# A change to a kernel

A Trainium2 kernel in raw Bass. Each change is traced through the code before it is run; then its result is given, and at the end why.

## The inputs

From the reference program:

~~~python
D_MODEL = 1024
BATCH = 1
SEQ = 512
DEPTH = 1
EPS = 1e-6
D_MIX = D_MODEL
GLA_HEADS = 4
GLA_DK = 64
GLA_DV = 128
GLA_WIDTH = GLA_HEADS * GLA_DV
GLA_QK_WIDTH = GLA_HEADS * GLA_DK
GLA_GATE_RANK = 16
GLA_GATE_NORMALIZER = 16.0
GLA_CHUNK = 64
SSD_HEADS = 8
SSD_HEAD_DIM = 64
SSD_WIDTH = SSD_HEADS * SSD_HEAD_DIM
SSD_GROUPS = 2
SSD_STATE = 64
SSD_CONV = 4
SSD_CHUNK = 128
SSD_BC_WIDTH = SSD_GROUPS * SSD_STATE
SSD_CONV_DIM = SSD_WIDTH + 2 * SSD_BC_WIDTH
IN_SIZES = (GLA_QK_WIDTH, GLA_QK_WIDTH, GLA_WIDTH, GLA_GATE_RANK, GLA_WIDTH,
            SSD_WIDTH, SSD_CONV_DIM, SSD_HEADS)
IN_TOTAL = (2 * GLA_QK_WIDTH + 2 * GLA_WIDTH + GLA_GATE_RANK
            + SSD_WIDTH + SSD_CONV_DIM + SSD_HEADS)
PEER_HEADS = 8
PEER_KEYS = 128
PEER_EXPERTS = PEER_KEYS * PEER_KEYS
PEER_TOPK = 16
PEER_DQ = 256
PEER_HALF = PEER_DQ // 2
PEER_BLOCK = 128
CHUNK = 64
D_CONV = 1024
CONV_WIDTH = 3
HEAD_DIM = 64
N_HEADS = 16
D_ATT = N_HEADS * HEAD_DIM
Q_BLOCK = 128
def setup_inputs(seed=0):
    out = dict(first_inputs(seed))
    for name, value in second_inputs(seed + 1).items():
        if name != "x":
            out[name + "_2"] = value
    return out
def setup_inputs(seed=0):
    import zlib
    import numpy as np
    out = dict(_drawn_inputs(seed))
    spreads = {}
    factors = {'conv_b_2': 4.179, 'norm_final_g_2': 2.887}
    for name, (base, spread) in spreads.items():
        noise = np.random.default_rng([zlib.crc32(name.encode()), seed]).standard_normal(out[name].shape)
        drawn = base * np.exp(spread * noise) if base else spread * noise
        out[name] = jnp.asarray(drawn.astype(out[name].dtype))
    for name, factor in factors.items():
        out[name] = (out[name] * factor).astype(out[name].dtype)
    return out
~~~

## The kernel

This version passes the check below. Parts that the changes do not touch are left out, as marked.

~~~python
from contextlib import ExitStack
import numpy as np
import concourse.bass as bass
from concourse import mybir
F32 = mybir.dt.float32
BF16 = mybir.dt.bfloat16
I32 = mybir.dt.int32
U32 = mybir.dt.uint32
ALU = mybir.AluOpType
ACT = mybir.ActivationFunctionType
AX_X = mybir.AxisListType.X
P = 128
T = 512
TB = T // P
D = 1024
KT = D // P
EPS = 1e-6
NEG = -1.0e30
LOWEST = -3.4e38
GH, GDK, GDV, GC = 4, 64, 128, 64
# ... lines 21 to 23 left out
SH, SP_, SG, SN, SCONV = 8, 64, 2, 64, 4
SJ = SH // SG
# ... lines 26 to 32 left out
EG, EPG, DE = 4, 8, 512
NE = EG * EPG
CAP = 64
PASSES = T // CAP
CW = 2048
RING = 4
# ... lines 39 to 49 left out
N_AO = KT
# ... lines 51 to 63 left out
C_AO = C_QC + N_QC
C_WO2 = C_AO + N_AO
C_MOE = C_WO2 + N_WO2
# ... lines 67 to 75 left out
SM_IN, SM_F, SM_R = 40, 16, EG + NE
O_IN, O_F, O_R = 0, KT * SM_IN, KT * (SM_IN + SM_F)
N_SPLIT = KT * (SM_IN + SM_F + SM_R)
O_G2 = N_SPLIT
N_SMALL = N_SPLIT + GQK
# ... lines 81 to 107 left out
ROWS = 8
# ... lines 109 to 118 left out
def build_program(nc, w_all, x_in, cols_in, small_in, rows_in, out):
    ctx = ExitStack()
    with ctx:
        def sb(name, shape, dt=F32):
            return ctx.enter_context(nc.sbuf_tensor(name, shape, dt))
        def sem(name):
            return ctx.enter_context(nc.semaphore(name))
# ... lines 126 to 128 left out
        res = sb("res", [P, TB, D])
        a_hi = sb("a_hi", [P, KT, T], BF16)
        a_lo = sb("a_lo", [P, KT, T], BF16)
        xn = sb("xn", [P, TB, D])
        cols = sb("cols", [P, N_COLS])
        small_hi = sb("small_hi", [P, N_SPLIT], BF16)
        small_lo = sb("small_lo", [P, N_SPLIT], BF16)
        ident = sb("ident", [P, P])
        ident_b = sb("ident_b", [P, P], BF16)
        tri_le = sb("tri_le", [P, P])
# ... lines 139 to 142 left out
        ones = sb("ones", [P, P])
# ... lines 144 to 147 left out
        sd = sb("sd", [P, 16])
        rstd = sb("rstd", [P, 16])
        ARENA = 19712
        arena = sb("arena", [P, ARENA])
        ps = ctx.enter_context(nc.psum_tensor("ps", [P, 8, 512], F32))
        def col(name, i=0, n=1):
            return cols[:, _cols[name] + i:_cols[name] + i + n]
        def view(at, *shape, dt=F32):
            n = int(np.prod(shape)) * (2 if dt == BF16 else 4) // 4
            assert at + n <= ARENA, (at, n)
            v = arena[:, at:at + n]
            if dt != F32:
                v = v.bitcast(dt)
            names = "abcd"[:len(shape)]
            return v.rearrange(f"p ({' '.join(names)}) -> p {' '.join(names)}",
                               **{c: s for c, s in zip(names, shape)}) if len(shape) > 1 else v
# ... lines 164 to 174 left out
        small = view(o, N_SMALL); k_endT = view(o, 2, TB, P); s_ssd = view(o, TB, SJ * SP_); o += 2 * T
# ... lines 176 to 238 left out
        iota_f = sb("iota_f", [P, P])
        iota_b = sb("iota_b", [P, P], BF16)
        tok_i = sb("tok_i", [P, TB], I32)
        tok_f = sb("tok_f", [P, TB])
# ... lines 243 to 249 left out
        m_split = view(4096, KT, 2, T, dt=BF16)
# ... lines 251 to 265 left out
        n_cum = view(13312, T)
# ... lines 267 to 272 stand in the diff
        o = 0
        sil = view(o, DE); o += DE
        hid_f = view(o, DE); o += DE
        hidT = view(o, DE // P, 2, CAP, dt=BF16); o += DE // P * CAP
        y_st = view(o, 2, D); o += 2 * D
# ... lines 278 to 284 stand in the diff
        g_num = view(o, TB); o += TB
        g_one = view(o, TB, EG); o += TB * EG
        le_all = view(o, TB, EG, EPG); o += TB * NE
        le_sel = view(o, TB, EPG); o += TB * EPG
        e_max = view(o, TB, 8); o += TB * 8
        e_idx = view(o, TB, 8, dt=U32); o += TB * 8
        e_num = view(o, 2, TB); o += 2 * TB
        e_of = view(o, 2, TB); o += 2 * TB
        r_exp = view(o, TB, EG + 1); o += TB * (EG + 1)
        g_sum = view(o, TB); o += TB
# ... lines 295 to 301 stand in the diff
        blk_u = view(o, 2, 2, TB, dt=U32); o += 4 * TB
        blk_f = view(o, 2, 2, TB); o += 4 * TB
        e_blk = view(o, 2, TB); o += 2 * TB
        to_y = view(o, 2, TB, dt=I32); o += 2 * TB
# ... lines 306 to 309 left out
        n_rows = view(o, 1); o += 1
        n_rows_i = view(o, 1, dt=I32); o += 1
        row_i = view(o, NE + 1, dt=I32); o += NE + 1
        row_n = view(o, NE); o += NE
# ... lines 314 to 319 stand in the diff
        x_dram = nc.dram_tensor("x_dram", (T, 2 * D), BF16, kind="Internal").ap()
        y_dram = nc.dram_tensor("y_dram", (PASSES * NE, CAP, D), F32, kind="Internal").ap()
        row = sb("row", [P, 2, D])
# ... lines 323 to 329 left out
        tok_half, tok_done, tok_out = sem("tok_half"), sem("tok_done"), sem("tok_out")
        cols_ld, small_ld = sem("cols_ld"), sem("small_ld")
# ... lines 332 to 338 stand in the diff
        sm_done, sm_out = sem("sm_done"), sem("sm_out")
# ... lines 340 to 349 left out
        row_ld, row_used = [sem(f"row_ld{b}") for b in range(2)], sem("row_used")
# ... lines 351 to 372 left out
        pk_hi, pk_lo, x_st = sem("pk_hi"), sem("pk_lo"), sem("x_st")
        rt_mm, rt_x, rt_e, rt_pick, rt_rank, rt_dest = (sem(n) for n in ("rt_mm", "rt_x", "rt_e", "rt_pick", "rt_rank", "rt_dest"))
        rt_all = sem("rt_all")
        rt_tok, rt_sum, rt_row = sem("rt_tok"), sem("rt_sum"), sem("rt_row")
        xe_ld = [sem(f"xe_ld{p}") for p in range(2)]
        xe_tp, xe_done = sem("xe_tp"), sem("xe_done")
        moe_ld = w_ld + [sem(f"moe_ld{s}") for s in range(RING, MOE_RING // 2)]
        moe_mm = sem("moe_mm")
        sil_done, hid_mul, hid_hi, hid_lo, hid_tp = (sem(n) for n in ("sil_done", "hid_mul", "hid_hi", "hid_lo", "hid_tp"))
        y_low, y_out = sem("y_low"), sem("y_out")
# ... lines 383 to 391 left out
        G_P1, G_WOUT, G_V2, G_WO2 = 0, 3, 5, 7
# ... lines 393 to 413 left out
        pairs_of = lambda r, i, c: r * (NE // 2) + i + c // 2
        def moe_loads(r, i, pair):
            before = C_MOE // RING if pair < RING else 0
# ... lines 417 to 420 left out
        def every_expert(first, step, last, looped=NE - 2):
# ... lines 422 to 428 left out
        def more_passes(eng, one_pass, gather=None):
# ... lines 430 to 453 left out
        def _(sp):
            for tb in range(TB):
                sp.dma_start(res[:, tb, :], x_in[tb * P:(tb + 1) * P, :]).then_inc(x_ld[tb], 16)
            sp.dma_start(cols[:, :], cols_in).then_inc(cols_ld, 16)
            for n in range(RING):
# ... lines 459 to 464 stand in the diff
                    sp.dma_start(w_st[:, s, :], w_all[i * RING + s]).then_inc(w_ld[s], 16)
            def one_pass(eng, r):
                for s in range(MOE_RING):
                    if s < RING:
                        sp.wait_ge(w_lo_done, C_MOE + r * PASS + (s + 1 - RING))
                    elif not isinstance(r, int):
                        sp.wait_ge(w_lo_done, C_MOE + r * PASS + (s + 1 - MOE_RING))
                    elif s < RING + ARENA_SLOTS:
                        sp.wait_ge(mix_lo, KT)
                    elif s < MOE_RING - 2:
# ... lines 475 to 482 stand in the diff
                        sp.wait_ge(w_lo_done, C_MOE + r * PASS + i * MOE_RING + (s + 1 - MOE_RING))
                        if s % 2 == 0:
                            pair = (s // 2 - 2) % (MOE_RING // 2)
                            sp.wait_ge(moe_ld[pair], moe_loads(r, i if s >= 4 else i - 1, pair))
                        sp.dma_start(moe_st[s], w_all[C_MOE + i * MOE_RING + s]).then_inc(moe_ld[s // 2], 16)
# ... lines 488 to 494 left out
        def _(pool):
# ... lines 496 to 573 left out
            load_row(4)
# ... lines 575 to 587 stand in the diff
                                        bass.IndirectOffsetOnAxis(ap=rows[0:CAP, p:p + 1], axis=0),
                                        bounds_check=T - 1, oob_is_err=False).then_inc(xe_ld[p], 16)
            def next_rows(i, c):
                pool.tensor_tensor(idx[0:CAP, c % 2:c % 2 + 1], row_i[0:CAP, bass.ds(2 * i + c, 1)], zero_i[0:CAP, 0:1], ALU.add)
            def gather_next(r, i, c):
                pool.wait_ge(xe_tp, 2 * moe(r, i, c) + 2)
                next_rows(i, c + 1)
                gather(c % 2)
                pool.drain()
            def store(r, i, c):
                pool.wait_ge(y_out, moe(r, i, c) + 2)
                pool.dma_start(y_dram[moe(r, i, c)], y_st[0:CAP, c % 2, :]).then_inc(y_stored[c % 2], 16)
            pool.memset(row_i[:, NE:NE + 1], 0)
# ... lines 601 to 607 stand in the diff
                    pool.drain()
                    gather(0)
                    gather(1)
# ... lines 611 to 617 stand in the diff
            def last(r):
# ... lines 619 to 621 left out
                for p in range(2):
                    pool.wait_ge(y_stored[p], 16 * (pairs_of(r, 0, NE) + 1))
# ... lines 624 to 632 left out
        def _(pe):
# ... lines 634 to 639 left out
            def feature_tile(f, n, half, r_hi, r_lo, bank=None, cols=slice(0, T), done=True):
# ... lines 641 to 644 left out
                for kt in range(KT):
                    w = slice(half * D + kt * P, half * D + (kt + 1) * P)
                    last = mm3(dst, w_hi[:, n % RING, w], w_lo[:, n % RING, w], r_hi[:, kt, cols], r_lo[:, kt, cols],
# ... lines 648 to 654 stand in the diff
                        chunk(n + part)
                    for k in range(4):
                        kt = part * 4 + k
                        w = slice(k * 512, (k + 1) * 512)
# ... lines 659 to 668 stand in the diff
                        pe.wait_ge(split, before + (part + 1) * KT // 2)
# ... lines 670 to 868 left out
            def turn(use, tb, bank=0):
                transpose_rows(use, groups=range(2 * tb, 2 * tb + 2), bank=bank)
# ... lines 871 to 1011 left out
            for u in range(len(UNITS) + 3):
                if u < len(UNITS):
# ... lines 1014 to 1021 left out
                    bank = score_bank[u % 3]
# ... lines 1023 to 1057 left out
            for j in range(KT):
# ... lines 1059 to 1061 left out
                if j >= 2:
# ... lines 1063 to 1104 stand in the diff
                        kt, w = part * 4 + j, slice(j * DE, (j + 1) * DE)
                        if within and kt == KT // 2:
                            pe.wait_ge(hid_mul, moe(r, i, c))
                        last = mm3(ps[0:CAP, bank, :], xeT[:, c % 2, 0, kt, :], xeT[:, c % 2, 1, kt, :],
                                   w_hi[:, (k + part) % RING, w], w_lo[:, (k + part) % RING, w], kt == 0, kt == KT - 1)
# ... lines 1110 to 1122 stand in the diff
                last.then_inc(hid_tp, 1)
            def down_both(k, part, j, half):
                f, w = part * 2 + j, slice(j * D + half * 512, j * D + (half + 1) * 512)
# ... lines 1126 to 1130 left out
            def expert_down(r, i, c, k):
                pe.wait_ge(hid_lo, moe(r, i, c) + 1)
                pe.wait_ge(y_out, moe(r, i, c) + 1)
                for part in range(2):
                    chunk(C_MOE + r * PASS + 12 * i + (k + part))
                    for product in (down_both, down_rest) if part == 0 else (down_rest, down_both):
                        for j in range(2):
                            for half in range(2):
# ... lines 1139 to 1152 stand in the diff
                    expert_rows(r, i, c + 1)
                expert_down(r, i, c - 1, 6 * c)
                expert_up(r, i, c)
# ... lines 1156 to 1165 left out
        def _(act):
# ... lines 1167 to 1173 left out
            def ahead(n):
                while split[0] <= min(n + AHEAD, C_MOE - 1):
                    hi(split[0])
                    split[0] += 1
            def norm(use, tb, ready, count, src=None):
                act.wait_ge(ready, count)
                act.activation(xn[:, tb, :], res[:, tb, :] if src is None else src, ACT.Square, accum_out=ss[:, tb:tb + 1])
                act.drain()
                act.activation(sd[:, tb:tb + 1], ss[:, tb:tb + 1], ACT.Sqrt, scale=1.0 / D, bias=eps[:, :]).then_inc(sd_done, 1)
            def transposed(use, weight=None, dst=a_hi, blocks=range(TB), bank=0, banks=2):
                for n in range(2 * blocks[0], 2 * blocks[-1] + 2):
                    act.wait_ge(tp_done, KT * use + n + 1)
                    if weight is None:
                        act.activation(dst[:, (n % 2) * 4:(n % 2) * 4 + 4, (n // 2) * P:(n // 2 + 1) * P],
                                       ps[:, bank + n % banks, :].rearrange("p (k t) -> p k t", k=4), ACT.Copy).then_inc(tp_hi, 1)
                    else:
                        act.activation(dst[:, n, :], ps[:, bank + n % 2, :], ACT.Copy, scale=weight(n)).then_inc(tp_hi, 1)
            act.wait_ge(const_step, 1)
            act.activation(sd[:, 15:16], eps[:, :], ACT.Sqrt)
            for tb in range(TB):
                if tb == TB - 1:
                    transposed(0, blocks=[0], banks=4)
                norm(0, tb, x_ld[tb], 16)
            transposed(0, blocks=[1], banks=4)
# ... lines 1198 to 1204 stand in the diff
            for m in range(2 * N_P1F):
                ahead(C_P1F + m // 2)
                act.wait_ge(ft_done, F_P1 + m + 1)
                bank = ps[:, 4 + (F_P1 + m) % 4, :]
                if m < 4:
# ... lines 1210 to 1215 stand in the diff
                if m == 2:
# ... lines 1217 to 1451 left out
            for u, (h, qb) in enumerate(UNITS):
                n = (qb + 1) * P
                j, at = h // 2, u % 8
# ... lines 1455 to 1489 left out
            mix_high(KT - 1)
# ... lines 1491 to 1507 stand in the diff
            def silu(r, i, c, k):
                wait(act, hid_mul, moe(r, i, c))
                act.wait_ge(moe_mm, r * PASS + 12 * i + (k + 2 + RING))
                act.activation(sil[0:CAP, :], ps[0:CAP, 0, :], ACT.Silu).then_inc(sil_done, 1)
            def hidden_hi(r, i, c):
                act.wait_ge(hid_tp, moe(r, i, c) + 1)
                act.activation(hidT[:, :, 0, :], ps[:, 4, 0:DE // P * CAP].rearrange("p (f t) -> p f t", t=CAP), ACT.Copy).then_inc(hid_hi, 1)
            def outputs(r, i, c, k):
                act.wait_ge(moe_mm, r * PASS + 12 * i + (k + 2 + RING))
                act.wait_ge(y_stored[c % 2], 16 * (pairs_of(r, i, c) + 1))
                act.activation(y_st[0:CAP, c % 2, :].rearrange("p (b n) -> p b n", b=2), ps[CAP:2 * CAP, 2:4, :], ACT.Copy).then_inc(y_low, 1)
            def first(r):
# ... lines 1520 to 1531 stand in the diff
                hi_of(r, i, k + 3)
                hidden_hi(r, i, c - 1)
                hi_of(r, i, k + 4)
# ... lines 1535 to 1546 left out
                outputs(r, 0, NE - 1, PASS - 2)
# ... lines 1548 to 1560 stand in the diff
            def lo(n):
# ... lines 1562 to 1566 left out
            def ahead(n):
                while split[0] <= min(n + AHEAD, C_MOE - 1):
                    lo(split[0])
                    split[0] += 1
            def normalise(use, tb, dst=xn, done=xn_done, src=None, at=None):
                dve.wait_ge(sd_done, at or TB * use + tb + 1)
                dve.reciprocal(rstd[:, tb:tb + 1], sd[:, tb:tb + 1])
                dve.drain()
                if tb == 0:
                    dve.wait_ge(row_ld[use % 2], 16 * (use // 2 + 1))
                dve.scalar_tensor_tensor(dst[:, tb, :], res[:, tb, :] if src is None else src, rstd[:, tb:tb + 1], row[:, use % 2, :], ALU.mult, ALU.mult).then_inc(done, 1)
                if tb == TB - 1:
                    dve.drain().then_inc(row_used, 1)
            def transposed(use, weight=None, dst_hi=a_hi, dst_lo=a_lo, blocks=range(TB), bank=0, banks=2):
                for n in range(2 * blocks[0], 2 * blocks[-1] + 2):
                    dve.wait_ge(tp_hi, KT * use + n + 1)
                    if weight is None:
                        part = (slice(None), slice((n % 2) * 4, (n % 2) * 4 + 4), slice((n // 2) * P, (n // 2 + 1) * P))
                        dve.tensor_tensor(dst_lo[part], ps[:, bank + n % banks, :].rearrange("p (k t) -> p k t", k=4), dst_hi[part], ALU.subtract).then_inc(tp_lo, 1)
                    else:
                        dve.scalar_tensor_tensor(dst_lo[:, n, :], ps[:, bank + n % 2, :], weight(n), dst_hi[:, n, :],
                                                 ALU.mult, ALU.subtract).then_inc(tp_lo, 1)
# ... lines 1589 to 1596 left out
            for half in range(2):
                rows = slice(half * GC, (half + 1) * GC)
# ... lines 1599 to 1608 stand in the diff
                    for j in range(2):
# ... lines 1610 to 2012 left out
            for u in range(len(UNITS) + 3):
                if u < len(UNITS):
# ... lines 2015 to 2019 left out
                    j, at = h // 2, u % 8
# ... lines 2021 to 2052 left out
            for j in range(KT):
# ... lines 2054 to 2057 left out
                dve.drain()
                dve.tensor_tensor(mix_s[:, j % 2, :], prod_s[:, j % 2, :], m1[:, j, :], ALU.add).then_inc(mix_done, 1)
# ... lines 2060 to 2077 stand in the diff
                    dve.drain()
                for s in range(2):
                    dve.scalar_tensor_tensor(tok_now[:, s, :], blk_f[:, 0, s, :], now, tok_1[:, :], ALU.is_equal, ALU.mult)
                dve.drain()
                dve.tensor_tensor(tok_e.rearrange("p s t e -> p (s t) e"), e_one.rearrange("p s t e -> p (s t) e"),
                                  tok_now.rearrange("p s t -> p (s t)").unsqueeze(2).to_broadcast([P, 2 * TB, NE]), ALU.mult).then_inc(rt_tok, 1)
            def lo_of(r, i, k):
# ... lines 2085 to 2107 stand in the diff
            dve.tensor_reduce(le_sel, le_all.rearrange("p t g e -> p t e g"), AX_X, ALU.add)
            dve.drain()
            for tb in range(TB):
                dve.max(e_max[:, tb, :], le_sel[:, tb, :])
# ... lines 2112 to 2133 stand in the diff
            dve.tensor_reduce(rank_f, e_rank, AX_X, ALU.add)
# ... lines 2135 to 2140 left out
            dve.tensor_copy(blk_f, blk_u)
            dve.memset(now, 0.0)
            dve.drain()
# ... lines 2144 to 2164 stand in the diff
                dve.tensor_tensor(y, ps[0:CAP, 2:4, :], y, ALU.add).then_inc(y_out, 1)
            def hidden(r, i, c, k):
                dve.wait_ge(sil_done, moe(r, i, c) + 1)
                dve.wait_ge(moe_mm, r * PASS + 12 * i + (k + 2 + RING))
                dve.tensor_tensor(hid_f[0:CAP, :], sil[0:CAP, :], ps[0:CAP, 1, :], ALU.mult).then_inc(hid_mul, 1)
# ... lines 2170 to 2172 left out
            def first(r):
# ... lines 2174 to 2178 left out
                dve.scalar_tensor_tensor(row_i[0:CAP, 0:NE], ps[0:CAP, 5, 0:NE], -1.0, row_n[0:CAP, :], ALU.add, ALU.add).then_inc(rt_row, 1)
# ... lines 2180 to 2187 stand in the diff
            def step(r, i, c, more=True):
# ... lines 2189 to 2227 left out
def _rows(v, at=0):
# ... lines 2229 to 2266 left out
    router = np.concatenate([a["w_router_group_2"], a["w_router_expert_2"].transpose(1, 0, 2).reshape(D, NE)], 1)
# ... lines 2268 to 2270 left out
    small = np.concatenate([by_part(small_in), by_part(fl), by_part(router), gate2], 1)
# ... lines 2272 to 2292 left out
~~~

## The check

Each version is built for the chip and then run in the instruction-level simulator with its race detector on. The run must end, and the outputs must be finite and agree with the reference within bounds. A version can fail by a data race, a semaphore race, a deadlock, NaN or inf, wrong values, a read of memory that it has not written, or a refusal by the build. The simulator fills memory that was never written with NaN and refuses most reads of bytes that still belong to an earlier tile. The race detector takes semaphore waits and drains, with what follows from them, as order. Queue order serves between TensorE's matmuls and transposes, except in the row-tile case below; on another engine it does not order a compute instruction's write after an earlier compute instruction's read, whatever the distance. It also counts as data races, when nothing orders them, two engines on one PSUM bank and 32-partition quadrant, reads included; two matmuls from different row tiles of one tiling mode into one bank and quadrant; and two Pool instructions in which different Q7 cores both read or both write the same 16 partitions, the cores being counted from each operand's start partition. A wait on an engine's compute instruction covers its earlier compute instructions. Most reads of SBUF or PSUM bytes last written under another tensor's name are refused, padding included.

## Change 1, to the kernel above

~~~diff
--- before.py
+++ after.py
@@ -267,6 +267,7 @@
         sg_s = view(17920, 2, T)
         f_one = view(18944, T)
         head_b = sb("head_b", [P, AH], BF16)
+        ffn_row = sb("ffn_row", [P, KT])
         pk = view(0, TB, 2, D, dt=BF16)
         x_g = view(4096, 2, 2, D, dt=BF16)
         xeT = view(6144, 2, 2, KT, CAP, dt=BF16)
@@ -278,7 +279,7 @@
         assert o <= TB * D
         y_g = view(0, TB, 2, D)
         o = TB * 2 * D
-        lr = view(o, TB, SM_R); o += TB * SM_R
+        lr = ps[:, 2, 0:TB * SM_R].rearrange("p (t n) -> p t n", t=TB)
         lr_g = view(o, TB, 8); o += TB * 8
         g_max = view(o, TB, 8); o += TB * 8
         g_idx = view(o, TB, 8, dt=U32); o += TB * 8
@@ -295,7 +296,7 @@
         w_den = view(o, TB); o += TB
         w_tok = view(o, 2, TB); o += 2 * TB
         e_one = view(o, 2, TB, NE); o += 2 * TB * NE
-        e_any = view(o, TB, NE); o += TB * NE
+        e_any = view(o, TB, NE, dt=BF16); o += TB * NE // 2
         e_rank = view(o, 2, TB, NE); o += 2 * TB * NE
         rank_f = view(o, 2, TB); o += 2 * TB
         rank_u = view(o, 2, TB, dt=U32); o += 2 * TB
@@ -314,6 +315,13 @@
         tok_1 = view(o, TB); o += TB
         idx = view(o, 2, dt=I32); o += 2
         ARENA_SLOTS = 4
+        after = o + ARENA_SLOTS * CW
+        s_0 = view(after, TB, CAP, dt=BF16); after += TB * CAP // 2
+        r_0 = view(after, TB); after += TB
+        e_eq = view(after, 2, TB, EPG); after += 2 * TB * EPG
+        e_two = view(after, TB, EPG); after += TB * EPG
+        tri_b = view(after, P, dt=BF16); after += P // 2
+        ones_b = view(after, P, dt=BF16)
         moe_st = ([w_st[:, s, :] for s in range(RING)] + [view(o + s * CW, CW) for s in range(ARENA_SLOTS)]
                   + [v[:, :, :].rearrange("p k t -> p (k t)").bitcast(F32) for v in (a_hi, a_lo)]
                   + [xn_flat[:, s * CW:(s + 1) * CW] for s in range(2)])
@@ -332,7 +340,7 @@
         x_ld = [sem(f"x_ld{tb}") for tb in range(TB)]
         small_hi_done, small_done = sem("small_hi_done"), sem("small_done")
         const_step, const_done = sem("const_step"), sem("const_done")
-        res_done = sem("res_done")
+        res_done, ffn_ld = sem("res_done"), sem("ffn_ld")
         res2_done = sem("res2_done")
         sd_done, xn_done = sem("sd_done"), sem("xn_done")
         tp_done, tp_hi, tp_lo = sem("tp_done"), sem("tp_hi"), sem("tp_lo")
@@ -459,6 +467,7 @@
                 sp.dma_start(w_st[:, n, :], w_all[n]).then_inc(w_ld[n], 16)
                 if n == 0:
                     sp.dma_start(small, small_in).then_inc(small_ld, 16)
+            sp.dma_start(ffn_row[:, :], rows_in[4].rearrange("o (k p) -> p (o k)", p=P), allow_slow_non_contiguous=True).then_inc(ffn_ld, 16)
             with sp.Fori(1, C_MOE // RING) as i:
                 for s in range(RING):
                     sp.wait_ge(w_lo_done, i * RING + (s + 1 - RING))
@@ -475,8 +484,6 @@
                         sp.wait_ge(rt_mm, 1)
                     else:
                         sp.wait_ge(pk_lo, TB)
-                        for p in range(2):
-                            sp.wait_ge(xe_ld[p], 16)
                     sp.dma_start(moe_st[s], w_all[C_MOE + s]).then_inc(moe_ld[s // 2], 16)
                 with sp.Fori(1, PASS // MOE_RING) as i:
                     for s in range(MOE_RING):
@@ -575,13 +582,15 @@
             load_row(5)
             for tb in range(TB):
                 pool.wait_ge(xn_done, 5 * TB + tb + 1)
+                if tb == TB - 1:
+                    pool.wait_ge(row_ld[0], 16 * 3)
+                    pool.tensor_tensor(xn[:, tb, :], xn[:, tb, :], row[:, 0, :], ALU.mult)
+                    pool.drain()
                 pool.tensor_copy(pk[:, tb, 0, :], xn[:, tb, :]).then_inc(pk_hi, 1)
                 pool.wait_ge(pk_hi, tb + 1)
                 pool.tensor_tensor(pk[:, tb, 1, :], xn[:, tb, :], pk[:, tb, 0, :], ALU.subtract).then_inc(pk_lo, 1)
                 pool.wait_ge(pk_lo, tb + 1)
                 pool.dma_start(x_dram[tb * P:(tb + 1) * P, :], pk[:, tb, :, :].rearrange("p a d -> p (a d)")).then_inc(x_st, 16)
-            pool.memset(x_g[0:CAP, :, :, :].rearrange("p b a d -> p (b a d)"), 0.0)
-            pool.drain()
             pool.wait_ge(x_st, 16 * TB)
             def gather(p, rows=idx):
                 pool.indirect_dma_start(x_g[0:CAP, p, :, :].rearrange("p a d -> p (a d)"), None, x_dram,
@@ -601,7 +610,6 @@
             def first(r):
                 pool.wait_ge(rt_row, r + 1)
                 if isinstance(r, int):
-                    gather(0, row_i)
                     gather(1, row_i)
                 else:
                     pool.tensor_tensor(idx[0:CAP, 0:2], row_i[0:CAP, 0:2], zero_i[0:CAP, :], ALU.add)
@@ -611,7 +619,12 @@
                     pool.drain()
                 next_rows(0, 2)
                 pool.drain()
-                gather_next(r, 0, 2)
+                if isinstance(r, int):
+                    next_rows(0, 3)
+                    gather(0)
+                    pool.drain()
+                else:
+                    gather_next(r, 0, 2)
             def step(r, i, c):
                 gather_next(r, i, c + 2)
                 store(r, i, c - 1)
@@ -648,7 +661,7 @@
                                kt == 0, kt == KT - 1)
                 if done:
                     last.then_inc(ft_done, 1)
-            def block_tiles(n, banks, l_hi, l_lo, tb):
+            def block_tiles(n, banks, l_hi, l_lo, tb, between=None):
                 rows = slice(tb * P, (tb + 1) * P)
                 for part in range(2):
                     if tb == 0:
@@ -659,10 +672,14 @@
                         last = mm3(ps[:, banks[tb], :], l_hi[:, kt, rows], l_lo[:, kt, rows],
                                    w_hi[:, (n + part) % RING, w], w_lo[:, (n + part) % RING, w],
                                    kt == 0, kt == KT - 1)
+                        if between and k < 3:
+                            between(tb, part, k)
                     if part == 1:
                         last.then_inc(tok_done, 1)
                     elif tb == TB - 1:
                         last.then_inc(tok_half, 1)
+                    if between:
+                        between(tb, part, 3)
             def token_tiles(n, bank, l_hi, l_lo, split=None, before=0, behind=None):
                 for part in range(2):
                     if split is not None:
@@ -1063,42 +1080,73 @@
                     pe.wait_ge(mix_done, j - 1)
                 feature_tile(ao_out(j) - 1, C_AO + j, 1, c_hi, c_lo, bank=7 - 2 * (j % 2))
             token_tiles(C_WO2, 0, m_split[:, :, 0, :], m_split[:, :, 1, :], mix_lo)
-            for tb in range(TB):
-                block_tiles(C_WO2 + 2, range(4, 8), m_split[:, :, 0, :], m_split[:, :, 1, :], tb)
-                if tb == TB - 1:
-                    pe.drain().then_inc(moe_mm, RING)
-                if tb:
-                    turn(5, tb - 1)
+            def turn_res(n):
+                tb, half = n // 2, n % 2
+                pe.wait_ge(tp_lo, 5 * KT + n - 1)
+                pe.wait_ge(res_done, 2 * TB + tb + 1 if half else 2 * TB)
+                for m in range(4):
+                    kt = half * 4 + m
+                    last = pe.transpose(ps[:, half, m * P:(m + 1) * P], res[:, tb, kt * P:(kt + 1) * P], ident[:, :])
+                last.then_inc(tp_done, 1)
             def router(tb):
+                pe.wait_ge(small_done, 3)
                 pe.wait_ge(tp_lo, 5 * KT + 2 * tb + 2)
                 for kt in range(KT):
                     rows, w = slice(tb * P, (tb + 1) * P), slice(O_R + kt * SM_R, O_R + (kt + 1) * SM_R)
                     last = mm3(ps[:, 2, tb * SM_R:(tb + 1) * SM_R], a_hi[:, kt, rows], a_lo[:, kt, rows], small_hi[:, w], small_lo[:, w],
                                kt == 0, kt == KT - 1)
                 return last
-            for tb in range(TB - 1):
-                router(tb)
-            turn(5, TB - 1)
+            def turns(tb, part, k):
+                if (tb, part, k) == (0, 1, 3):
+                    turn_res(0)
+                if (tb, part, k) == (1, 0, 3):
+                    turn_res(1)
+                if tb >= 2 and (part, k) == (0, 3):
+                    turn_res(2 * tb - 2)
+                    turn_res(2 * tb - 1)
+                if (tb, part, k) == (2, 1, 3):
+                    router(0)
+                if (tb, part, k) == (TB - 1, 1, 1):
+                    router(1)
+                if (tb, part, k) == (TB - 1, 1, 2):
+                    turn_res(2 * TB - 2)
+            for tb in range(TB):
+                block_tiles(C_WO2 + 2, range(4, 8), m_split[:, :, 0, :], m_split[:, :, 1, :], tb, turns)
+            pe.drain().then_inc(moe_mm, RING)
+            router(TB - 2)
+            turn_res(2 * TB - 1)
             router(TB - 1).then_inc(rt_mm, 1)
             pe.wait_ge(rt_pick, 1)
-            pe.matmul(ps[:, 3, 0:TB * NE].rearrange("p (t e) -> p t e", e=NE), tri_le[:, :], e_any, start=True, stop=False)
+            pe.matmul(ps[:, 3, 0:TB * NE].rearrange("p (t e) -> p t e", e=NE), tri_b, e_any, start=True, stop=False)
             for b in range(TB - 1):
-                last = pe.matmul(ps[:, 3, (b + 1) * NE:TB * NE].rearrange("p (t e) -> p t e", e=NE), ones[:, :],
+                last = pe.matmul(ps[:, 3, (b + 1) * NE:TB * NE].rearrange("p (t e) -> p t e", e=NE), ones_b,
                                  e_any[:, b, :].unsqueeze(1).to_broadcast([P, TB - 1 - b, NE]), start=False, stop=b == TB - 2)
             last.then_inc(rt_rank, 1)
             for b in range(TB):
-                last = pe.matmul(ps[:, 4, 0:NE], ones[:, :], e_any[:, b, :], start=b == 0, stop=b == TB - 1)
+                last = pe.matmul(ps[:, 4, 0:NE], ones_b, e_any[:, b, :], start=b == 0, stop=b == TB - 1)
             last.then_inc(rt_all, 1)
             pe.drain().then_inc(xe_tp, 4)
+            def expert_0_rows():
+                pe.wait_ge(rt_pick, 2)
+                for a in range(2):
+                    pe.wait_ge(pk_lo if a else pk_hi, TB)
+                    for half in range(2):
+                        for k in range(4):
+                            kt, at = half * 4 + k, (a * 4 + k) * CAP
+                            for tb in range(TB):
+                                last = pe.matmul(ps[:, 6 + half, at:at + CAP], pk[:, tb, a, kt * P:(kt + 1) * P], s_0[:, tb, :],
+                                                 start=tb == 0, stop=tb == TB - 1)
+                        if a:
+                            last.then_inc(xe_tp, 1)
             def expert_rows(r, i, c):
-                pe.wait_ge(xe_ld[c % 2], 16 * (pairs_of(r, i, c) + 1))
+                pe.wait_ge(xe_ld[c % 2], 16 * (pairs_of(r, i, c) + c % 2))
                 wait(pe, xe_done, moe(r, i, c))
                 for a in range(2):
                     for kt in range(KT):
                         last = pe.matmul(ps[:, 6 + a, kt * CAP:(kt + 1) * CAP], x_g[0:CAP, c % 2, a, kt * P:(kt + 1) * P],
                                          ident_b[0:CAP, 0:CAP], start=True, stop=True)
                     last.then_inc(xe_tp, 1)
-            def expert_in(r, i, c, k, bank, within=None):
+            def expert_in(r, i, c, k, bank, within=None, behind=None):
                 for part in range(2):
                     chunk(C_MOE + r * PASS + 12 * i + (k + part))
                     for j in range(4):
@@ -1110,13 +1158,15 @@
                         if within and kt == KT // 2:
                             within()
                     last.then_inc(moe_mm, 1)
+                    if behind and part == 0:
+                        behind()
             def expert_gate(r, i, c, within=None):
                 wait(pe, sil_done, moe(r, i, c))
                 pe.wait_ge(xe_done, moe(r, i, c) + 1)
                 expert_in(r, i, c, 6 * c - 2 if c else 0, 0, within)
-            def expert_up(r, i, c):
+            def expert_up(r, i, c, behind=None):
                 wait(pe, hid_mul, moe(r, i, c))
-                expert_in(r, i, c, 6 * c + 2, 1)
+                expert_in(r, i, c, 6 * c + 2, 1, behind=behind)
             def expert_hidden(r, i, c):
                 for f in range(DE // P):
                     last = pe.transpose(ps[:, 4, f * CAP:(f + 1) * CAP], hid_f[0:CAP, f * P:(f + 1) * P], ident[0:CAP, 0:CAP])
@@ -1139,14 +1189,16 @@
                                 last = product(k, part, j, half)
                     last.then_inc(moe_mm, 1)
             def first(r):
+                if isinstance(r, int):
+                    expert_0_rows()
                 pe.wait_ge(rt_tok, r + 1)
                 for n in range(2 * TB):
                     last = pe.matmul(ps[0:CAP, 5, 0:NE], row_one[:, n // TB, n % TB, :], tok_e[:, n // TB, n % TB, :], start=n == 0, stop=n == 2 * TB - 1)
                 last.then_inc(rt_sum, 1)
-                expert_rows(r, 0, 0)
+                if not isinstance(r, int):
+                    expert_rows(r, 0, 0)
                 expert_gate(r, 0, 0)
-                expert_rows(r, 0, 1)
-                expert_up(r, 0, 0)
+                expert_up(r, 0, 0, lambda: expert_rows(r, 0, 1))
             def step(r, i, c, more=True):
                 expert_gate(r, i, c, lambda: expert_hidden(r, i, c - 1))
                 if more:
@@ -1198,7 +1250,7 @@
             ahead(-AHEAD)
             transposed(0, blocks=range(2, TB), banks=4)
             act.wait_ge(small_ld, 16)
-            act.activation(small_hi[:, :], small[:, 0:N_SPLIT], ACT.Copy).then_inc(small_hi_done, 1)
+            act.activation(small_hi[:, 0:O_R], small[:, 0:O_R], ACT.Copy).then_inc(small_hi_done, 1)
             act.wait_ge(const_done, 1)
             act.wait_ge(cols_ld, 16)
             d = slice(DT0, DT0 + SH)
@@ -1210,6 +1262,9 @@
                     act.activation(qk[:, m, :], bank, ACT.Copy, scale=GDK ** -0.5 if m < 2 else 1.0).then_inc(ft_out, 1)
                 else:
                     act.activation(xbc[:, m - 4, 4:], bank, ACT.Copy).then_inc(ft_out, 1)
+                if m == 2:
+                    act.wait_ge(small_done, 2)
+                    act.activation(small_hi[:, O_R:N_SPLIT], small[:, O_R:N_SPLIT], ACT.Copy).then_inc(small_hi_done, 1)
                 if m == 0:
                     act.wait_ge(sm_done, SM_IN_AT)
                     act.activation(sm[0:SM_IN, :], ps[0:SM_IN, 2, :], ACT.Copy).then_inc(sm_out, 1)
@@ -1491,17 +1546,30 @@
             ahead(C_WO2)
             act.wait_ge(tok_half, G_WO2 + 1)
             ahead(C_WO2 + 2)
-            for tb in range(TB):
-                norm(4, tb, res_done, TB + tb + 1)
-                if tb:
-                    transposed(5, blocks=[tb - 1])
-            transposed(5, blocks=[TB - 1])
+            def turned(n):
+                act.wait_ge(tp_done, 5 * KT + n + 1)
+                act.activation(a_hi[:, (n % 2) * 4:(n % 2) * 4 + 4, (n // 2) * P:(n // 2 + 1) * P],
+                               ps[:, n % 2, :].rearrange("p (k t) -> p k t", k=4), ACT.Copy).then_inc(tp_hi, 1)
+            for tb, before, behind in ((0, (0,), (1,)), (1, (), (2, 3)), (2, (), (4, 5, 6, 7)), (3, (), ())):
+                for n in before:
+                    turned(n)
+                norm(4, tb, res_done, 2 * TB + tb + 1)
+                for n in behind:
+                    turned(n)
+            act.wait_ge(rt_x, 1)
+            act.activation(xn[:, TB - 1, :], res[:, TB - 1, :], ACT.Copy, scale=rstd[:, TB - 1:TB]).then_inc(xn_done, 1)
             def hi_of(r, i, k):
                 s = k % RING
                 pair = k % MOE_RING // 2
                 act.wait_ge(moe_ld[pair], moe_loads(r, i + k // MOE_RING, pair))
                 act.wait_ge(moe_mm, r * PASS + 12 * i + (k + 1))
                 act.activation(w_hi[:, s, :], moe_st[k % MOE_RING], ACT.Copy).then_inc(w_hi_done, 1)
+            def rows_0_out():
+                for half in range(2):
+                    act.wait_ge(xe_tp, 4 + half + 1)
+                    last = act.activation(xeT[:, 0, :, half * 4:(half + 1) * 4, :],
+                                          ps[:, 6 + half, :].rearrange("p (a k t) -> p a k t", a=2, k=4), ACT.Copy)
+                last.then_inc(xe_done, 1)
             def rows_out(r, i, c):
                 act.wait_ge(xe_tp, 2 * moe(r, i, c) + 6)
                 act.activation(xeT[:, c % 2, :, :, :].rearrange("p a k t -> p a (k t)"), ps[:, 6:8, 0:KT * CAP], ACT.Copy).then_inc(xe_done, 1)
@@ -1520,12 +1588,18 @@
                 if not isinstance(r, int):
                     for k in range(AHEAD):
                         hi_of(r, 0, k)
-                rows_out(r, 0, 0)
+                    rows_out(r, 0, 0)
+                else:
+                    rows_0_out()
+                    act.wait_ge(rt_x, 2)
+                    act.activation(r_exp, r_exp, ACT.Exp).then_inc(rt_e, 1)
+                    act.drain().then_inc(y_out, 1)
+                    act.wait_ge(x_st, 16 * TB)
                 hi_of(r, 0, 3)
                 hi_of(r, 0, 4)
                 silu(r, 0, 0, 0)
+                hi_of(r, 0, 5)
                 rows_out(r, 0, 1)
-                hi_of(r, 0, 5)
                 hi_of(r, 0, 6)
             def step(r, i, c, more=True):
                 k = 6 * c - 2
@@ -1548,13 +1622,10 @@
             one_pass = every_expert(first, step, last)
             for k in range(AHEAD):
                 hi_of(0, 0, k)
-            act.wait_ge(rt_x, 1)
-            act.activation(r_exp, r_exp, ACT.Exp).then_inc(rt_e, 1)
-            act.drain().then_inc(y_out, 1)
             one_pass(act, 0)
             more_passes(act, one_pass)
             for tb in range(TB):
-                norm(5, tb, res_done, 2 * TB + tb + 1)
+                norm(5, tb, res_done, 3 * TB + tb + 1)
         @block.vector
         def _(dve):
             split = [0]
@@ -1599,10 +1670,17 @@
                 dve.tensor_copy(mask64[rows, :], tri_le[rows, rows])
             dve.wait_ge(cols_ld, 16)
             dve.wait_ge(small_hi_done, 1)
-            dve.tensor_tensor(small_lo[:, :], small[:, 0:N_SPLIT], small_hi[:, :], ALU.subtract).then_inc(small_done, 1)
+            dve.tensor_tensor(small_lo[:, 0:O_R], small[:, 0:O_R], small_hi[:, 0:O_R], ALU.subtract).then_inc(small_done, 1)
             d = slice(DT0, DT0 + SH)
             for m in range(2 * N_P1F):
                 ahead(C_P1F + m // 2)
+                if m == 0:
+                    dve.wait_ge(ffn_ld, 16)
+                    routed = small[:, O_R:N_SPLIT].rearrange("p (k n) -> p k n", k=KT)
+                    dve.tensor_tensor(routed, routed, ffn_row[:, :].unsqueeze(2).to_broadcast([P, KT, SM_R]), ALU.mult).then_inc(small_done, 1)
+                if m == 4:
+                    dve.wait_ge(small_hi_done, 2)
+                    dve.tensor_tensor(small_lo[:, O_R:N_SPLIT], small[:, O_R:N_SPLIT], small_hi[:, O_R:N_SPLIT], ALU.subtract).then_inc(small_done, 1)
                 if m == 1:
                     dve.wait_ge(sm_out, SM_IN_AT)
                     dve.tensor_scalar(dtm[d, 0, :], sm[d, :], col("dt_b")[d, :], None, ALU.add).then_inc(dt_x, 1)
@@ -2060,18 +2138,37 @@
                 if j:
                     mix_low(j - 1)
             mix_low(KT - 1)
-            for g in range(2):
-                ahead(C_WO2 + 2 * g)
-                for tb in range(TB):
-                    dve.wait_ge(tok_done, TB * (G_WO2 + g) + tb + 1)
-                    s = slice(g * 512, (g + 1) * 512)
-                    last = dve.tensor_tensor(res[:, tb, s], res[:, tb, s], ps[:, 4 * g + tb, :], ALU.add)
-                    if g == 1:
-                        last.then_inc(res_done, 1)
-                        normalise(4, tb)
-                        if tb:
-                            transposed(5, blocks=[tb - 1])
-            transposed(5, blocks=[TB - 1])
+            dve.tensor_copy(tri_b, tri_le[:, :])
+            dve.tensor_copy(ones_b, ones[:, :])
+            dve.memset(lr_g, LOWEST)
+            dve.tensor_scalar(tok_1, tok_f[:, :], 1.0, None, ALU.add)
+            def turned(n):
+                dve.wait_ge(tp_hi, 5 * KT + n + 1)
+                part = (slice(None), slice((n % 2) * 4, (n % 2) * 4 + 4), slice((n // 2) * P, (n // 2 + 1) * P))
+                dve.tensor_tensor(a_lo[part], ps[:, n % 2, :].rearrange("p (k t) -> p k t", k=4), a_hi[part], ALU.subtract).then_inc(tp_lo, 1)
+            def add_half(g, tb):
+                dve.wait_ge(tok_done, TB * (G_WO2 + g) + tb + 1)
+                s = slice(g * 512, (g + 1) * 512)
+                dve.tensor_tensor(res[:, tb, s], res[:, tb, s], ps[:, 4 * g + tb, :], ALU.add).then_inc(res_done, 1)
+            ahead(C_WO2)
+            for tb in range(TB):
+                add_half(0, tb)
+            ahead(C_WO2 + 2)
+            add_half(1, 0)
+            turned(0)
+            normalise(4, 0)
+            turned(1)
+            add_half(1, 1)
+            normalise(4, 1)
+            turned(2)
+            turned(3)
+            add_half(1, 2)
+            normalise(4, 2)
+            turned(4)
+            turned(5)
+            add_half(1, 3)
+            turned(6)
+            turned(7)
             def rows_of_pass(r):
                 if not isinstance(r, int):
                     dve.tensor_scalar(now, now, 1.0, None, ALU.add)
@@ -2085,23 +2182,19 @@
                 s = k % RING
                 dve.wait_ge(w_hi_done, r * PASS + 12 * i + (C_MOE + k + 1))
                 dve.tensor_tensor(w_lo[:, s, :], moe_st[k % MOE_RING], w_hi[:, s, :], ALU.subtract).then_inc(w_lo_done, 1)
-            dve.memset(lr_g, LOWEST)
-            dve.tensor_scalar(tok_1, tok_f[:, :], 1.0, None, ALU.add)
             dve.wait_ge(rt_mm, 1)
-            dve.tensor_copy(lr, ps[:, 2, 0:TB * SM_R].rearrange("p (t n) -> p t n", t=TB))
-            dve.drain()
             dve.tensor_copy(lr_g[:, :, 0:EG], lr[:, :, 0:EG])
             dve.drain()
             for tb in range(TB):
                 dve.max(g_max[:, tb, :], lr_g[:, tb, :])
+            dve.wait_ge(sd_done, 5 * TB)
+            dve.reciprocal(rstd[:, TB - 1:TB], sd[:, TB - 1:TB]).then_inc(rt_x, 1)
             dve.drain()
             for tb in range(TB):
                 dve.max_index(g_idx[:, tb, :], g_max[:, tb, :], lr_g[:, tb, :])
-            dve.tensor_tensor(r_exp[:, :, 0:EG], lr[:, :, 0:EG], g_max[:, :, 0:1].to_broadcast([P, TB, EG]), ALU.subtract)
             dve.drain()
-            dve.tensor_copy(g_num, g_idx[:, :, 0])
-            dve.drain()
-            dve.tensor_tensor(g_one, g_num.unsqueeze(2).to_broadcast([P, TB, EG]), iota_f[:, 0:EG].unsqueeze(1).to_broadcast([P, TB, EG]), ALU.is_equal)
+            dve.scalar_tensor_tensor(g_one, g_idx[:, :, 0:1].to_broadcast([P, TB, EG]), 0.0,
+                                     iota_f[:, 0:EG].unsqueeze(1).to_broadcast([P, TB, EG]), ALU.add, ALU.is_equal)
             dve.drain()
             dve.tensor_tensor(le_all, lr[:, :, EG:].rearrange("p t (g e) -> p t g e", g=EG), g_one.unsqueeze(3).to_broadcast([P, TB, EG, EPG]), ALU.mult)
             dve.drain()
@@ -2112,22 +2205,28 @@
             dve.drain()
             for tb in range(TB):
                 dve.max_index(e_idx[:, tb, :], e_max[:, tb, :], le_sel[:, tb, :])
-            dve.tensor_tensor(r_exp[:, :, EG:EG + 1], e_max[:, :, 1:2], e_max[:, :, 0:1], ALU.subtract).then_inc(rt_x, 1)
             dve.drain()
             for s in range(2):
-                dve.tensor_copy(e_num[:, s, :], e_idx[:, :, s])
+                dve.scalar_tensor_tensor(e_eq[:, s, :, :], e_idx[:, :, s:s + 1].to_broadcast([P, TB, EPG]), 0.0,
+                                         iota_f[:, 0:EPG].unsqueeze(1).to_broadcast([P, TB, EPG]), ALU.add, ALU.is_equal)
             dve.drain()
-            for s in range(2):
-                dve.scalar_tensor_tensor(e_of[:, s, :], g_num, float(EPG), e_num[:, s, :], ALU.mult, ALU.add)
+            dve.tensor_tensor(e_two, e_eq[:, 0, :, :], e_eq[:, 1, :, :], ALU.add)
             dve.drain()
-            for s in range(2):
-                dve.tensor_tensor(e_one[:, s, :, :], e_of[:, s, :].unsqueeze(2).to_broadcast([P, TB, NE]),
-                                  iota_f[:, 0:NE].unsqueeze(1).to_broadcast([P, TB, NE]), ALU.is_equal)
+            by_group = lambda v: v.unsqueeze(2).to_broadcast([P, TB, EG, EPG])
+            of_group = g_one.unsqueeze(3).to_broadcast([P, TB, EG, EPG])
+            dve.tensor_tensor(e_any.rearrange("p t (g e) -> p t g e", g=EG), by_group(e_two), of_group, ALU.mult).then_inc(rt_pick, 1)
+            dve.tensor_tensor(r_exp[:, :, 0:EG], lr_g[:, :, 0:EG], g_max[:, :, 0:1].to_broadcast([P, TB, EG]), ALU.subtract)
+            dve.tensor_tensor(r_exp[:, :, EG:EG + 1], e_max[:, :, 1:2], e_max[:, :, 0:1], ALU.subtract)
             dve.drain()
-            dve.tensor_tensor(e_any, e_one[:, 0, :, :], e_one[:, 1, :, :], ALU.add).then_inc(rt_pick, 1)
-            lo_of(0, 0, 0)
             dve.wait_ge(rt_rank, 1)
             up_to = ps[:, 3, 0:TB * NE].rearrange("p (t e) -> p t e", t=TB)
+            dve.tensor_tensor(r_0, up_to[:, :, 0], e_any[:, :, 0], ALU.mult)
+            dve.drain()
+            dve.tensor_tensor(s_0, r_0.unsqueeze(2).to_broadcast([P, TB, CAP]), iota_f[:, 1:CAP + 1].unsqueeze(1).to_broadcast([P, TB, CAP]),
+                              ALU.is_equal).then_inc(rt_pick, 1)
+            for s in range(2):
+                dve.tensor_tensor(e_one[:, s, :, :].rearrange("p t (g e) -> p t g e", g=EG), by_group(e_eq[:, s, :, :]), of_group, ALU.mult)
+            dve.drain()
             for s in range(2):
                 dve.tensor_tensor(e_rank[:, s, :, :], e_one[:, s, :, :], up_to, ALU.mult)
             dve.drain()
@@ -2144,21 +2243,31 @@
             dve.tensor_tensor(row_one.rearrange("p s t c -> p (s t) c"), blk_f[:, 1, :, :].rearrange("p s t -> p (s t)").unsqueeze(2).to_broadcast([P, 2 * TB, CAP]),
                               iota_f[:, 0:CAP].unsqueeze(1).to_broadcast([P, 2 * TB, CAP]), ALU.is_equal)
             rows_of_pass(0)
-            dve.scalar_tensor_tensor(e_blk, blk_f[:, 0, :, :], float(NE), e_of, ALU.mult, ALU.add)
-            dve.drain()
-            dve.scalar_tensor_tensor(to_y, e_blk, float(CAP), blk_f[:, 1, :, :], ALU.mult, ALU.add)
-            dve.wait_ge(rt_all, 1)
-            dve.tensor_reduce(n_rows, ps[:, 4, 0:NE], AX_X, ALU.max)
-            dve.drain()
-            dve.tensor_copy(n_rows_i, n_rows).then_inc(rt_dest, 1)
-            dve.wait_ge(rt_e, 1)
-            dve.tensor_reduce(g_sum, r_exp[:, :, 0:EG], AX_X, ALU.add)
-            dve.drain()
-            dve.scalar_tensor_tensor(w_den, r_exp[:, :, EG], 1.0, g_sum, ALU.add, ALU.mult)
-            dve.drain()
-            dve.reciprocal(w_tok[:, 0, :], w_den)
-            dve.drain()
-            dve.tensor_tensor(w_tok[:, 1, :], w_tok[:, 0, :], r_exp[:, :, EG], ALU.mult)
+            dve.tensor_tensor(r_exp, r_exp, rstd[:, 0:TB].unsqueeze(2).to_broadcast([P, TB, EG + 1]), ALU.mult).then_inc(rt_x, 1)
+            lo_of(0, 0, 0)
+            def late_routing():
+                dve.tensor_copy(g_num, g_idx[:, :, 0])
+                for s in range(2):
+                    dve.tensor_copy(e_num[:, s, :], e_idx[:, :, s])
+                dve.drain()
+                for s in range(2):
+                    dve.scalar_tensor_tensor(e_of[:, s, :], g_num, float(EPG), e_num[:, s, :], ALU.mult, ALU.add)
+                dve.drain()
+                dve.scalar_tensor_tensor(e_blk, blk_f[:, 0, :, :], float(NE), e_of, ALU.mult, ALU.add)
+                dve.drain()
+                dve.scalar_tensor_tensor(to_y, e_blk, float(CAP), blk_f[:, 1, :, :], ALU.mult, ALU.add)
+                dve.wait_ge(rt_all, 1)
+                dve.tensor_reduce(n_rows, ps[:, 4, 0:NE], AX_X, ALU.max)
+                dve.drain()
+                dve.tensor_copy(n_rows_i, n_rows).then_inc(rt_dest, 1)
+                dve.wait_ge(rt_e, 1)
+                dve.tensor_reduce(g_sum, r_exp[:, :, 0:EG], AX_X, ALU.add)
+                dve.drain()
+                dve.scalar_tensor_tensor(w_den, r_exp[:, :, EG], 1.0, g_sum, ALU.add, ALU.mult)
+                dve.drain()
+                dve.reciprocal(w_tok[:, 0, :], w_den)
+                dve.drain()
+                dve.tensor_tensor(w_tok[:, 1, :], w_tok[:, 0, :], r_exp[:, :, EG], ALU.mult)
             def outputs_add(r, i, c):
                 dve.wait_ge(y_low, moe(r, i, c) + 1)
                 y = y_st[0:CAP, c % 2, :].rearrange("p (b n) -> p b n", b=2)
@@ -2180,8 +2289,11 @@
                 if not isinstance(r, int):
                     lo_of(r, 0, 0)
                 lo_of(r, 0, 1)
-                for k in range(2, 5):
-                    lo_of(r, 0, k)
+                lo_of(r, 0, 2)
+                if isinstance(r, int):
+                    late_routing()
+                lo_of(r, 0, 3)
+                lo_of(r, 0, 4)
                 lo_of(r, 0, 5)
                 hidden(r, 0, 0, 2)
                 lo_of(r, 0, 6)
~~~

### Trace

1. The hunks, in order.
- `ffn_row` [P, 8] is a new SBUF tensor. `lr` becomes a PSUM bank 2 view and `e_any` becomes bf16.
- `after` adds `s_0`, `r_0`, `e_eq`, `e_two`, `tri_b`, `ones_b` behind the arena slots. `ffn_ld` is new.
- SP: `ffn_row` load added; the two `xe_ld` waits before slots 10 and 11 removed.
- Pool: the last token block is multiplied by `row`, the `x_g` memset is removed, and the first `gather(0, row_i)` is removed.
- PE: `between` in `block_tiles`, `turn_res`, early routers, bf16 rank matmuls, `expert_0_rows`, new `xe_ld` count.
- ACT: small split in two, `turned`, scaled copy to `xn`, `rows_0_out`, moved exp.
- DVE: small split, `add_half`, unscaled logits, late weights, `late_routing`.

2. Space. The views from 8192 to `idx` add about 1105 words plus lines 306-309, which are left out. Four slots add 8192 words and the tail 128+4+64+32+64+64 = 356. Even 1000 hidden words give 18845, below 19712, and `view` asserts it. `tri_b` then lies probably inside `sg_s` (17920 to 18944). It is written after `mix_low(KT - 1)`, and the last mix add stands behind `dve.drain()`. The views at lines 251-265 are not visible, so whether `lr_g` at 8192 touches `mix_s` cannot be settled. The printed lines show no overlap.

3. Small weights. Does every consumer see the right value? DVE inc 1 covers 0:O_R. At m=0 DVE waits `ffn_ld` 16, scales in place, inc 2. ACT at m=2 waits `small_done` 2, copies, `small_hi_done` 2. DVE at m=4 waits that, subtracts, inc 3. PE `router` waits 3. ACT's earlier read is now only 0:O_R, so the in-place write meets no reader. No cycle arises, since SP issues `ffn_row` before its weight loop. `small` shares bytes with `k_endT`; its writers are left out.

4. `res_done` counts. Four were there before. `add_half(0, tb)` raises it to 8, `add_half(1, tb)` to 9..12. `norm(4, tb)` waits 8+tb+1 and the final norm 12+tb+1, consistent with the four additional increments.

5. `turn_res` by hand. n=0 after block 0: `tp_lo` ≥ 39, `res_done` ≥ 8, so banks 0..3 have been read by DVE. n=1: `res_done` ≥ 9, bank 1. n=2 needs `tp_lo` 41, meaning `turned(0)` has freed bank 0. n=3: 42 and 10. n=6 needs 45; n=7 needs 46 and 12. Half-0 transposes read columns 0..511 while `add_half(1, ...)` writes 512..1023, so they are disjoint.

6. Is there a cycle? ACT runs turned 0, norm 0, turned 1, norm 1, turned 2-3, norm 2, turned 4-7, norm 3. DVE runs add 0, turned 0, normalise 0, turned 1, add 1, normalise 1, turned 2-3, add 2, normalise 2, turned 4-5, add 3, turned 6-7. PE at block 2 part 0 needs `res_done` 10; block 1 has already posted `tok_done`, and DVE needs only transposes 0 and 1. At block 3 `turn_res(5)` needs 11, which needs turned 2-3, issued in block 2. `turn_res(7)` needs 12, after block 3. All advance.

7. Accumulation. Interleaved transposes and routers use banks 0, 1, 2 while groups are open in 4..7. The Trainium skill's PSUM page says `first_mm` clears bits of its own bank only, so the open group keeps its bits. Each router group in bank 2 finishes before the next starts.

8. Routing values. The logits are of unscaled `res` times g·W. `rstd` is positive, so the maxima and indices stay. `r_exp` holds differences and is multiplied by `rstd[:, 0:TB]` before Exp, which waits `rt_x` 2. `rstd` 0..2 come from `normalise`, 3 from the reciprocal; drains follow. `lr` is the only PSUM input of each DVE instruction using it, and is last read before `rt_pick` 1. 0/1 in bf16 is exact and both matmul operands are bf16.

9. Last block of `xn`. ACT Square writes it, drains, then copies with scale after `rt_x` 1, raising `xn_done` to 24. Pool waits 24 and `row_ld[0]` 48 (uses 0, 2, 4), multiplies, drains, and then packs. `row_used` loses one increment for use 4. Row buffers alternate, so load 5 follows use 3; the wait inside `load_row` is left out, but no load 6 is printed.

10. Semaphore race on `xn_done`: do DVE and ACT increments mix? ACT's increment follows `rt_x` 1, a DVE increment later than normalise 0..2, so the order is fixed. `rt_x`, `rt_pick` and `small_done` come from DVE alone.

11. Expert 0. `s_0` equals 1 where the inclusive rank is slot+1; unselected tokens give 0 and iota starts at 1, width 64 inside 128. `expert_0_rows` waits `rt_pick` 2, `pk_hi` 4, `pk_lo` 4; half 0 fills bank 6, and `xe_tp` 5 comes after a=1, while bank 7 ends at 6. `rows_0_out` waits 5 and 6. Expert 1 then makes 8, as `gather_next` for c=3 asks (2·3+2). The rank-minus-one lines are left out, but the ordering agrees with `row_one` starting at slot 0.

12. Gather counts. c=1: 16·(0+1)=16. c=2: 16·(1+0)=16, the first gather on slot 0. Pass 0 has 15 even gathers, so pass 1 c=0 waits 16·16 and that gather is the sixteenth. `gather(0)` reads idx column 0 after a drain; `next_rows(0, 3)` writes column 1, drained before use.

13. `x_g` without the memset: does an out-of-bounds row expose unwritten bytes? x_g covers 4096..6144, which m_split (4096..8192) filled with finite bf16 under the same tensor `arena`. Identity products stay finite and the unused rows are not collected. This closes.

14. `sil`, `hid_f`, `y_st` at 0..3328 overlay `pk`. ACT now waits `x_st` 64 before `silu`, and `silu` waits `moe_mm` 6, after PE's pk reads. The DMA reads and PE reads are both covered. Slots 10 and 11 overwrite `xn` after `pk_lo` 4, which follows every reader.

15. Late routing. ACT's exp follows `rows_0_out`, which needs only PE and Pool. DVE does `lo_of` 1, 2 and then waits `rt_e`; the `hi_of` loop for those stands before `first`. Bank 4 is read for `n_rows` before `hidden` posts `hid_mul`, which `expert_hidden` needs before writing bank 4. `hi_of(5)` needs `moe_mm` 6, posted by the gate, before expert 1's rows; it cannot block.

16. Every traced suspicion closes. The riskiest new access is the unscaled, unmemset overlay at `pk`/`sil`, closed by `act.wait_ge(x_st, 16 * TB)`. Remaining doubt lies in the hidden arena views under `lr_g` and `small`, and in the shape of `rows_in`. The forecast is a pass.

Verdict before the run: it passes the check (chance of passing: 77 in 100).

### Result

The version passed the check. It also gave the right result on a Trainium2 chip.

## Why change 1 passed

A near version failed with a semaphore race:

~~~text
SemaphoreRace: Activation (I-13334) waits for semaphore $112 small_ld >= 16, which can be met by SP (I-58) (incremented it to 16) and also by SP (I-62) (incremented it to 32): on hardware the wait may pass after either.
~~~

From that version to this one:

~~~diff
--- before.py
+++ after.py
@@ -341,5 +341,5 @@
         small_hi_done, small_done = sem("small_hi_done"), sem("small_done")
         const_step, const_done = sem("const_step"), sem("const_done")
-        res_done = sem("res_done")
+        res_done, ffn_ld = sem("res_done"), sem("ffn_ld")
         res2_done = sem("res2_done")
         sd_done, xn_done = sem("sd_done"), sem("xn_done")
@@ -468,5 +468,5 @@
                 if n == 0:
                     sp.dma_start(small, small_in).then_inc(small_ld, 16)
-            sp.dma_start(ffn_row[:, :], rows_in[4].rearrange("o (k p) -> p (o k)", p=P), allow_slow_non_contiguous=True).then_inc(small_ld, 16)
+            sp.dma_start(ffn_row[:, :], rows_in[4].rearrange("o (k p) -> p (o k)", p=P), allow_slow_non_contiguous=True).then_inc(ffn_ld, 16)
             with sp.Fori(1, C_MOE // RING) as i:
                 for s in range(RING):
@@ -1676,5 +1676,5 @@
                 ahead(C_P1F + m // 2)
                 if m == 0:
-                    dve.wait_ge(small_ld, 32)
+                    dve.wait_ge(ffn_ld, 16)
                     routed = small[:, O_R:N_SPLIT].rearrange("p (k n) -> p k n", k=KT)
                     dve.tensor_tensor(routed, routed, ffn_row[:, :].unsqueeze(2).to_broadcast([P, KT, SM_R]), ALU.mult).then_inc(small_done, 1)
@@ -2188,5 +2188,5 @@
             for tb in range(TB):
                 dve.max(g_max[:, tb, :], lr_g[:, tb, :])
-            dve.wait_ge(sd_done, 5 * TB + TB)
+            dve.wait_ge(sd_done, 5 * TB)
             dve.reciprocal(rstd[:, TB - 1:TB], sd[:, TB - 1:TB]).then_inc(rt_x, 1)
             dve.drain()
~~~

The fault nearest at hand was the completion count of the added `ffn_row` load. In the near version that DMA also incremented `small_ld`. ACT's `act.wait_ge(small_ld, 16)` guards its read of `small`, while DVE waited for 32. The message says 16 can be met by SP I-58 or by I-62, which took the count to 32. These are the `small` load and the `ffn_row` load, the only two that the printed lines put on `small_ld`; the three `w_st` loads for n = 1 to 3 stand between them, which fits the numbers 58 and 62. A wait met in part by the second load's increments would not show that `small` has landed.

The diff also lowers DVE's wait on `sd_done` from 24 to 20, which the message does not concern. By the printed counts `norm(4, TB - 1)` brings `sd_done` to 20, and 24 needs `norm(5, ...)`, which ACT reaches only after its wait for the `rt_x` that stands behind DVE's wait. The old wait would thus have been a deadlock of its own, inferred from the code and not shown by the run.

The deciding rule is the message's. The Trainium skill's DMA page supports it: a DMA's full increment is 16, made up of independent engine completions, and two DMAs in flight on one semaphore can fill each other's count.

Here the load does `.then_inc(ffn_ld, 16)`, and DVE does `dve.wait_ge(ffn_ld, 16)` before it reads `ffn_row`. Each semaphore has one printed DMA behind its 16. DVE's in-place scaling of `small` is still ordered after the `small` load through `small_hi_done` 1, which ACT posts only after its own wait. ACT then takes the scaled part after `small_done` 2, DVE splits it after `small_hi_done` 2, and `router` waits for `small_done` 3. The version passed the check and gave the right result on a chip.

The trace in hindsight. The forecast was right. Steps 3 to 15 carry it. Step 3 names `ffn_ld` 16 but never asks which other DMA could meet that wait or ACT's wait on `small_ld`; step 10 checks semaphore sharing only between engines. No step counts the new wait on `sd_done`.

Two details are false. Step 15, "needs only PE and Pool": `expert_0_rows` also waits for `rt_pick` 2 from DVE. Both that and `rt_x` 2 come before DVE's wait on `rt_e`, so the order holds. Step 16, "unmemset overlay at `pk`/`sil`": the removed memset covered `x_g`, words 4096 to 6144, while `sil` starts at 0.

Steps 2, 3, 9 and 11 lean on left-out lines, and step 2 guesses the place of `tri_b`. The pass settles those doubts, and that of the shape of `rows_in`, for the check.

To carry over. When a change adds a DMA, list every increment and every wait on the semaphore it signals. If another load in flight uses it and some wait asks for less than the total, that wait can be met by the wrong load, unless the increment it does not count is ordered after the wait or after the increments that it counts.
